# A change to a kernel

A Trainium2 kernel in raw Bass for eight cores. Each change is traced through the code before it is run; then its result is given, and at the end why.

## The inputs

From the reference program:

~~~python
D_MODEL = 1024
BATCH = 8
SEQ = 2048
DEPTH = 2
HEAD_DIM = 64
A_HEADS = 4
DILATED_PATTERNS = ((128, 1), (512, 4), (2048, 16))
WIN_BLOCK = 64
B_HEADS = 8
MLA_Q_LORA = 384
MLA_KV_LORA = 256
MLA_NOPE = 64
MLA_ROPE = 32
MLA_V = 64
ROPE_THETA = 10000.0
C_HEADS = 4
DIFF_QK = 32
DIFF_V = 64
D_FF = 2816
QUERY_BLOCK = 128
EPS = 1e-6
NEG_INF = -1e30
A_COLS = 3 * A_HEADS * HEAD_DIM
B_COLS = MLA_Q_LORA + MLA_KV_LORA + MLA_ROPE
C_COLS = 2 * (C_HEADS * 2 * DIFF_QK) + C_HEADS * DIFF_V
N_IN = A_COLS + B_COLS + C_COLS
D_MIX = A_HEADS * HEAD_DIM + B_HEADS * MLA_V + C_HEADS * DIFF_V
def setup_inputs(seed: int = 0) -> dict:
    key = jax.random.key(seed)
    ks = iter(jax.random.split(key, 32))
    f32 = jnp.float32
    def dense(shape, fan_in):
        return jax.random.normal(next(ks), shape, f32) * (fan_in ** -0.5)
    def gain(shape):
        return 1.0 + 0.02 * jax.random.normal(next(ks), shape, f32)
    return {
        "x": jax.random.normal(next(ks), (BATCH, SEQ, D_MODEL), f32),
        "positions": jnp.broadcast_to(jnp.arange(SEQ, dtype=jnp.int32), (BATCH, SEQ)),
        "ffn1_norm": gain((DEPTH, D_MODEL)),
        "ffn1_w_gate": dense((DEPTH, D_MODEL, D_FF), D_MODEL),
        "ffn1_w_up": dense((DEPTH, D_MODEL, D_FF), D_MODEL),
        "ffn1_w_down": dense((DEPTH, D_FF, D_MODEL), D_FF),
        "mix_norm": gain((DEPTH, D_MODEL)),
        "w_in": dense((DEPTH, D_MODEL, N_IN), D_MODEL),
        "mla_q_norm": gain((DEPTH, MLA_Q_LORA)),
        "mla_w_uq": dense((DEPTH, MLA_Q_LORA, B_HEADS * (MLA_NOPE + MLA_ROPE)), MLA_Q_LORA),
        "mla_kv_norm": gain((DEPTH, MLA_KV_LORA)),
        "mla_w_ukv": dense((DEPTH, MLA_KV_LORA, B_HEADS * (MLA_NOPE + MLA_V)), MLA_KV_LORA),
        "diff_lambda_q1": 0.1 * jax.random.normal(next(ks), (DEPTH, DIFF_QK), f32),
        "diff_lambda_k1": 0.1 * jax.random.normal(next(ks), (DEPTH, DIFF_QK), f32),
        "diff_lambda_q2": 0.1 * jax.random.normal(next(ks), (DEPTH, DIFF_QK), f32),
        "diff_lambda_k2": 0.1 * jax.random.normal(next(ks), (DEPTH, DIFF_QK), f32),
        "diff_head_norm": gain((DEPTH, DIFF_V)),
        "w_out": dense((DEPTH, D_MIX, D_MODEL), D_MIX),
        "ffn2_norm": gain((DEPTH, D_MODEL)),
        "ffn2_w_gate": dense((DEPTH, D_MODEL, D_FF), D_MODEL),
        "ffn2_w_up": dense((DEPTH, D_MODEL, D_FF), D_MODEL),
        "ffn2_w_down": dense((DEPTH, D_FF, D_MODEL), D_FF),
        "final_norm": gain((D_MODEL,)),
    }
~~~

## The kernel

This version passes the check below. Parts that the changes do not touch are left out, as marked.

~~~python
import math
import collections
import contextlib
import numpy as np
import ml_dtypes
import concourse.bass as bass
import concourse.mybir as mybir
from concourse.bass_utils import run_bass_kernel_spmd
F32 = mybir.dt.float32
BF16 = mybir.dt.bfloat16
F16 = mybir.dt.float16
I32 = mybir.dt.int32
# ... lines 13 to 22 left out
LAG = 3
CB = 1440
def _host_consts():
# ... lines 26 to 32 left out
    cmask = c.astype(ml_dtypes.bfloat16)
# ... lines 34 to 68 left out
class Tally:
    def __init__(self):
        self.count, self.mark, self.dry, self.sem = {}, {}, True, {}
        self.slot, self.freed = collections.defaultdict(int), set()
    def up(self, name, key, by=1):
        c = self.count[name] = self.count.get(name, 0) + by
        if self.dry:
            assert (name, key) not in self.mark, (name, key)
            self.mark[(name, key)] = c
        assert self.mark[(name, key)] == c, (name, key)
        return self.sem.get(name), by
    def free(self, s, key):
        assert self.dry or self.slot[key] == s
        self.freed.add(key)
        return self.sem.get("free%d" % s), 1
    def dma(self, name, key):
        return self.up(name, key, 16)
    def at(self, name, key):
        return 1 if self.dry else self.mark[(name, key)]
# ... lines 88 to 94 left out
        self.e, self.T, self.seen = e, T, {}
    def wait_ge(self, name, value):
        if value > self.seen.get(name, 0):
            if not self.T.dry:
                self.e.wait_ge(self.T.sem[name], value)
            self.seen[name] = value
class Slots:
    def __init__(self, T):
        self.T, self.i, self.prev, self.n = T, 0, {}, [0] * 4
    def take(self, key, s=None):
# ... lines 105 to 107 left out
        before = self.prev.get(s)
        self.prev[s] = key
        self.T.slot[key] = s
# ... lines 111 to 115 left out
def layout(arena_ap, ps, dr, out):
    t = L()
    t.dr, t.out, t.ps = dr, out, ps
    t.SL = [ps[:, i * 1024:(i + 1) * 1024] for i in range(4)]
    A = Arena(arena_ap, ARENA_WORDS)
    t.xT = A.alloc(8 * S * 4, F32).rearrange("p (c t) -> p c t", c=8)
    t.cst = A.alloc(384 * 4, F32)
    t.ones = A.alloc(128 * 2, BF16)
    t.ident = A.alloc(128 * 4, F32)
    t.col = {}
# ... lines 126 to 132 left out
        t.col[name] = n
# ... lines 134 to 143 left out
    t.diagA = z(140, 512 * 2, F16)
# ... lines 145 to 158 left out
    t.mixed = z(32, 8 * S * 2, BF16).rearrange("p (c t) -> p c t", c=8)
    t.cmask = z(56, 4096 * 2, BF16)
    t.wst = [z(128 + 6 * i, 8 * 384 * 2, BF16) for i in range(2)]
    t.PT = [z(120 + 2 * i, 1024 * 2, BF16) for i in range(4)]
# ... lines 163 to 166 left out
    t.k = [z(100 + 4 * i, S * 2, BF16) for i in range(2)]
    t.sqb = [z(92 + 2 * i, 1024 * 2, BF16) for i in range(3)]
    t.accB = z(108, 1024 * 4, F32)
    t.bcB = z(112, 1024 * 4, F32)
    t.wukv = z(116, 2 * 1024 * 2, BF16).rearrange("p (c f) -> p c f", c=2)
    t.wqc = t.wst[1].rearrange("p (c h e) -> p c h e", c=3, h=8)
    t.qA = [z(64 + 4 * i, S * 2, BF16) for i in range(2)]
    t.kA = [z(72 + 4 * i, S * 2, BF16) for i in range(2)]
    t.vA = z(80, 16 * 384 * 2, BF16).rearrange("p (k r e) -> p k r e", k=16, r=2)
    t.qC = [z(92 + 4 * i, S * 2, BF16) for i in range(2)]
    t.kC = [z(100 + 4 * i, S * 2, BF16) for i in range(2)]
    t.vC = z(108, 16 * 384 * 2, BF16).rearrange("p (k r e) -> p k r e", k=16, r=2)
    t.dist = z(0, 16 * 512 * 2, F16).rearrange("p (k q) -> p k q", k=16)
    t.acc = [z(16 + 4 * i, 1024 * 4, F32) for i in range(2)]
    t.bc = z(24, 1024 * 4, F32)
    t.oC = z(90, 512 * 4, F32)
    t.sqC = z(136, 512 * 2, BF16)
    t.rsn = z(137, 512 * 4, F32)
    t.diagC = z(139, 512 * 2, F16)
    t.wout = z(64, 8 * D * 2, BF16).rearrange("p (c f) -> p c f", c=8)
    t.gfin = z(0, D * 4, F32)
    t.yb = [z(4 + 4 * i, D * 4, F32) for i in range(4)]
    t.junk = z(20, D * 4, F32)
    t.ssq = z(24, 16 * 4, F32)
    return t
_MASK = np.asarray(_host_consts()[1]).astype(np.float32)
def b_steps():
    return [(h, qh, kt) for h in range(8) for qh in range(2) for kt in range(16)]
def ac_steps():
    seq, g = [], 0
    for kind, n in (("a", 2), ("c", 4)):
        for qc in range(4):
            kts = list(range(16))
            if kind == "a":
                kts = [kt for kt in kts if _MASK[:, qc * 512 - 128 * kt + 1920:][:, 0:512].any()]
            for u in range(n):
                seq += [(kind, qc, u, kt, g, kt == kts[0], kt == kts[-1]) for kt in kts]
                g += 1
    return seq
B_SEQ, AC_SEQ = b_steps(), ac_steps()
AC_END = {x[4]: i for i, x in enumerate(AC_SEQ) if x[6]}
AC_N = len(AC_SEQ)
UNIT_AT = {4: 0, 6: 1, 9: 2, 11: 3, 13: 4, 20: 5, 22: 6, 25: 7, 27: 8, 29: 9}
def dist_loads(kind, qc):
# ... lines 211 to 219 stand in the diff
for _l in range(DEPTH):
    STAGES += [("ffn", _l, 1), ("mix", _l, 0), ("ffn", _l, 2)]
def x_done(m, dc, th):
    l = m // 3
    if m % 3 == 1:
        return ("d", 2 * l, 1, dc, th)
    if m % 3 == 2:
        return ("wo", l, th, dc)
    return ("d", 2 * l - 1, 1, dc, th)
# ... lines 229 to 232 left out
def unit_order(first):
    return [(0, 0), (1, 0), (0, 1), (1, 1)] if first else [(0, 0), (0, 1), (1, 0), (1, 1)]
def sp_program(e, t, T):
    w = Waits(e, T)
    def loadx(tt):
        if tt >= 8:
            s = T.slot[("x", tt - 8)]
# ... lines 240 to 252 left out
    for l in range(DEPTH):
        for name, key, n in (("g1_", "ffn1_norm", 8), ("gm_", "mix_norm", 8), ("g2_", "ffn2_norm", 8),
                             ("gq_", "mla_q_norm", 3), ("gkv_", "mla_kv_norm", 2)):
            if (name, l) != ("g1_", 0):
                e.dma_start(out=cs(t, name + str(l), n), in_=t.dr[key][l].rearrange("(c p) -> p c", p=128),
                            allow_slow_non_contiguous=True).then_inc(*T.dma("cst", (name, l)))
        g64 = t.dr["diff_head_norm"][l].rearrange("(p o) -> p o", o=1)
        gd = t.col["gdh_%d" % l]
        for half in range(2):
            e.dma_start(out=t.cst[64 * half:64 * half + 64, gd:gd + 1], in_=g64,
                        allow_slow_non_contiguous=True).then_inc(*T.dma("cst", ("gdh", l, half)))
        for name, key in (("lq1_", "diff_lambda_q1"), ("lk1_", "diff_lambda_k1"),
                          ("lq2_", "diff_lambda_q2"), ("lk2_", "diff_lambda_k2")):
            e.dma_start(out=cs(t, name + str(l), 32), in_=t.dr[key][l].partition_broadcast(128),
                        allow_slow_non_contiguous=True).then_inc(*T.dma("cst", (name, l)))
    e.dma_start(out=t.diagA, in_=t.dr["c_diag"][:, 0:512]).then_inc(*T.dma("cst", "diagA"))
    e.dma_start(out=t.poski, in_=t.dr["positions"].rearrange("(t p) -> p t", p=128),
                allow_slow_non_contiguous=True).then_inc(*T.dma("cst", "all"))
    w.wait_ge("tab", T.at("tab", "sign"))
    e.dma_start(out=t.dr["i_tab"], in_=t.tab0[64:128, :]).then_inc(*T.dma("tabst", 0))
    for n in range(64):
        w.wait_ge("dist", T.at("dist", n))
        e.dma_start(out=t.dr["i_dist"][n], in_=t.dout[n % 2]).then_inc(*T.dma("dst%d" % (n % 2), n))
    def sums_out(kind, l, g, parts):
        key = ("acc", kind, l, g)
        s = T.slot[key]
        w.wait_ge("free%d" % s, T.at("free%d" % s, key))
        for i, (dst, src) in enumerate(parts):
            e.dma_start(out=dst, in_=src).then_inc(*T.dma("den", key if i == len(parts) - 1 else (key, i)))
        w.wait_ge("rcp", T.at("rcp", key))
        e.dma_start(out=t.dr["i_den"][g % 2].rearrange("(p i) -> p i", i=8), in_=t.den[g % 2]).then_inc(*T.dma("drt", key))
        w.wait_ge("drt", T.at("drt", key))
        if (kind, g) in (("b", 0), ("ac", 0)):
            return
        old = ("acc", kind, l, g - 1)
        w.wait_ge("fin", T.at("fin", old))
    for l in range(DEPTH):
        key = ("d", 2 * l, 1, 7, 1)
        w.wait_ge("full%d" % T.slot[key], T.at("full%d" % T.slot[key], key))
        w.wait_ge("tabst", T.at("tabst", 0))
        e.dma_start(out=t.tab[64:128, :], in_=t.dr["i_tab"]).then_inc(*T.dma("tabld", l))
        e.dma_start(out=t.cmask, in_=t.dr["c_mask"]).then_inc(*T.dma("cmask", l))
        for g in range(16):
            hh = g // 2 % 2
            dn = (1 - hh) * 64
            sums_out("b", l, g, [(t.den[g % 2], t.accB[dn:dn + 1, :])])
            e.dma_start(out=t.bcB[hh * 64:hh * 64 + 64, :], in_=t.dr["i_den"][g % 2].partition_broadcast(64)).then_inc(
                *T.dma("bc", ("acc", "b", l, g)))
        key = ("cv", l, 3)
        w.wait_ge("full%d" % T.slot[key], T.at("full%d" % T.slot[key], key))
        e.dma_start(out=t.diagC, in_=t.dr["c_diag"][:, 512:1024]).then_inc(*T.dma("diagC", l))
        for g in range(24):
# ... lines 305 to 307 left out
            if g < 8:
                sums_out("ac", l, g, [(d[0:64, :], a[64:65, 0:512]), (d[64:128, :], a[0:1, 512:1024])])
                for hh in range(2):
                    key = ("acc", "ac", l, g)
                    e.dma_start(out=t.bc[hh * 64:hh * 64 + 64, 0:512],
                                in_=row[hh * 512:(hh + 1) * 512].partition_broadcast(64)).then_inc(
                                    *T.dma("bc", key if hh else (key, 0)))
            else:
                hh = g % 2
                dn = (1 - hh) * 64
                sums_out("ac", l, g, [(d, a[dn:dn + 1, :])])
                e.dma_start(out=t.bc[hh * 64:hh * 64 + 64, :], in_=row.partition_broadcast(64)).then_inc(
                    *T.dma("bc", ("acc", "ac", l, g)))
    for th in range(2):
        key = ("u", 43, 1, th)
        w.wait_ge("full%d" % T.slot[key], T.at("full%d" % T.slot[key], key))
    e.dma_start(out=t.gfin, in_=t.dr["final_norm"].partition_broadcast(128)).then_inc(*T.dma("gfin", 0))
    for tt in range(16):
        s = T.slot[("y", tt)]
        w.wait_ge("free%d" % s, T.at("free%d" % s, ("y", tt)))
# ... lines 328 to 330 left out
def pool_program(e, t, T):
# ... lines 332 to 342 left out
    def load_dist(l, kind, end=4):
        for qc in range(1 if (kind, end) == ("c", 4) else 0, end):
            for j, last in dist_loads(kind, qc):
                if last is None:
                    w.wait_ge(*full(("cv", l, 3)))
                else:
                    key = ("sc", l, last)
                    w.wait_ge("free%d" % T.slot[key], T.at("free%d" % T.slot[key], key))
# ... lines 351 to 358 left out
    for kind, l, which in STAGES:
# ... lines 360 to 417 left out
def pe_program(e, t, T):
    w = Waits(e, T)
    R = Slots(T)
    st = {"np": 0, "nd": 0, "s": 0}
    def slot(key, s=None):
        s, before = R.take(key, s)
        if before is not None:
            w.wait_ge("free%d" % s, T.at("free%d" % s, before))
        return s
    def freed(key):
        s = T.slot[key]
        w.wait_ge("free%d" % s, T.at("free%d" % s, key))
# ... lines 430 to 445 left out
    def ffn(l, which):
# ... lines 447 to 449 left out
        for g, (f0, nfc) in enumerate(GROUPS):
            for p in range(nfc // 2):
# ... lines 452 to 455 left out
                first = g == 0 and p == 0
                for j, th in unit_order(first):
# ... lines 458 to 461 left out
                    for g_, nm in ((0, "g"), (1, "u")):
                        key = (nm, n_, j, th)
                        s = slot(key)
                        for c in range(8):
                            w.wait_ge("h", T.at("h", (m, th, c)))
                            for n in range(2):
                                tq = th * 2 + n
# ... lines 469 to 474 left out
            for dc in range(8):
                b = st["nd"] % 3
                w.wait_ge("wd%d" % b, T.at("wd%d" % b, st["nd"]))
# ... lines 478 to 497 left out
    def proj(key, m, wv, c0, th):
        s = slot(key)
        for c in range(8):
            w.wait_ge("h", T.at("h", (m, th, c)))
            for n in range(2):
                tq = th * 2 + n
# ... lines 504 to 528 left out
    def prep(l, h, u):
# ... lines 530 to 544 left out
        else:
            for kk in range(8):
                kt = (u - 8) * 8 + kk
# ... lines 548 to 551 left out
    def group_b(l):
        w.wait_ge("wb", T.at("wb", (l, "ukv")))
        w.wait_ge("wst1", T.at("wst1", (l, 3)))
        for key in (("cq", l, 1, 2), ("ckv", l, 1, 1)):
# ... lines 556 to 559 left out
        for i in range(256 + 2):
            if i < 256:
                h, qh, kt = B_SEQ[i]
# ... lines 563 to 573 left out
            if i >= 2:
                h, qh, kt = B_SEQ[i - 2]
# ... lines 576 to 583 left out
                ins.then_inc(*T.up("pv", ("b", l, i - 2)))
    def project_ac(l):
        m = 3 * l + 1
        R.i = 0
        for i, kind in ((4, "a"), (6, "c")):
            wv = piece(l, i, 384)
            for j, (nm, p) in enumerate((("q", 0), ("q", 1), ("k", 0))):
# ... lines 591 to 594 left out
                proj(("pj", l, kind + "k", 1, th), m, wv, 0, th)
            for k4 in range(4):
                key = (kind + "v", l, k4)
                s = slot(key)
                for kk in range(4):
                    kt = k4 * 4 + kk
                    for c in range(8):
                        ins = e.matmul(t.SL[s][:, kk * 256:(kk + 1) * 256], t.hT[:, c, kt * 128:(kt + 1) * 128],
                                       wv[:, c, 128:384], start=(c == 0), stop=(c == 7))
                ins.then_inc(*T.up("full%d" % s, key))
# ... lines 605 to 612 stand in the diff
                    for th in range(2):
                        freed(("pj", l, kind + nm, p, th))
            for k4 in range(4):
                freed((kind + "v", l, k4))
# ... lines 617 to 671 stand in the diff
        w.wait_ge("mixed", T.at("mixed", (l, 1, 1)))
        for k in range(16):
            th, dc = k // 8, k % 8
            if k == 5:
                s = slot(("nss", l, 3, 1), 3)
                head_sums(l, 3, 1, s)
            if k == 8:
                w.wait_ge("mixed", T.at("mixed", (l, 3, 1)))
            if k == 15:
                ss(m, 13)
            key = ("wo", l, th, dc)
            s = slot(key, k % 2)
            for c in range(8):
                for n in range(2):
                    ins = e.matmul(t.SL[s][:, n * 512:(n + 1) * 512], t.wout[:, c, dc * 128:(dc + 1) * 128],
                                   t.mixed[:, c, th * 1024 + n * 512:th * 1024 + (n + 1) * 512], start=(c == 0), stop=(c == 7))
# ... lines 688 to 693 left out
    transposes(0, 8)
    w.wait_ge("ones", T.at("ones", 0))
    for k in range(8):
        ss(0, k)
    for kind, l, which in STAGES:
        if kind == "ffn":
            ffn(l, which)
            continue
        R.i = 0
# ... lines 703 to 709 stand in the diff
        for c in range(8):
            freed(("d", 3, 1, c, tt // 8))
            ins = e.transpose(t.SL[s][:, c * 128:(c + 1) * 128], t.xT[:, c, tt * 128:(tt + 1) * 128], t.ident)
        ins.then_inc(*T.up("full%d" % s, ("y", tt)))
def act_program(e, t, T):
    w = Waits(e, T)
    st = {"np": 0, "k": 0}
    c_eps = cs(t, "rc", 1, 3)
    def full(key):
        s = T.slot[key]
        return s, "full%d" % s, T.at("full%d" % s, key)
    def freed(key):
        s = T.slot[key]
        w.wait_ge("free%d" % s, T.at("free%d" % s, key))
    def load(lo, hi):
        for tt in range(lo, hi):
            s, nm, v = full(("x", tt))
            w.wait_ge(nm, v)
            e.copy(t.xT[:, :, tt * 128:(tt + 1) * 128], t.SL[s].rearrange("p (c t) -> p c t", c=8)).then_inc(
                *T.free(s, ("x", tt)))
    def square(m, k):
# ... lines 731 to 736 left out
        if k >= 4:
            old = norm_items(m)[k - 4]
            w.wait_ge("ssd", T.at("ssd", (m,) + old))
        e.activation(t.sq[k % 4], t.xT[:, dc, th * 1024:(th + 1) * 1024], AF.Square).then_inc(*T.up("sq", (m, dc, th)))
    def scale(m, th):
        key = ("n", m, th)
# ... lines 743 to 745 left out
        e.activation(t.rs[:, tsl], t.SL[s], AF.Ln, bias=c_eps, scale=1.0 / D).then_inc(*T.free(s, key))
        freed(key)
        e.activation(t.rs[:, tsl], t.rs[:, tsl], AF.Exp, scale=-0.5).then_inc(*T.up("rs", (m, th)))
# ... lines 749 to 752 left out
    def ffn(l, which):
        f = 2 * l + which - 1
        m = 3 * l + (0 if which == 1 else 2)
        for g, (f0, nfc) in enumerate(GROUPS):
            for p in range(nfc // 2):
                n_ = st["np"]
                st["np"] += 1
                first = g == 0 and p == 0
                for j, th in unit_order(first):
                    if m == 0 and first and (j, th) == (0, 1):
# ... lines 763 to 767 left out
                        for l_ in range(DEPTH):
                            for nm in ("t1_", "t2_"):
                                e.activation(cs(t, nm + str(l_)), cs(t, nm + str(l_)), AF.Exp).then_inc(
# ... lines 771 to 779 left out
                    e.activation(t.sg[k % 2], t.SL[s], AF.Silu).then_inc(*T.free(s, key))
# ... lines 781 to 784 left out
    def latents(l):
        for nm, nchunk, nfeat in (("cq", 3, 384.0), ("ckv", 2, 256.0)):
            for th in range(2):
                for ci in range(nchunk):
                    s, sem, v = full((nm, l, th, ci))
                    w.wait_ge(sem, v)
                    old = (nm + "ss", l, 0) if th else (("cqss", l, 1) if nm == "ckv" else None)
                    if old:
                        w.wait_ge("full%d" % T.slot[old], T.at("full%d" % T.slot[old], old))
                    e.activation(t.sqb[ci], t.SL[s], AF.Square).then_inc(*T.up("lsq", (nm, l, th, ci)))
# ... lines 795 to 797 left out
                old = (nm, l, 0, nchunk - 1) if th else (("cq", l, 1, 2) if nm == "ckv" else None)
                if old:
                    freed(old)
                e.activation(t.bcB, t.SL[s], AF.Ln, bias=c_eps, scale=1.0 / nfeat).then_inc(*T.free(s, key))
                freed(key)
                e.activation(t.bcB, t.bcB, AF.Exp, scale=-0.5).then_inc(*T.up("lrs", (nm, l, th)))
    def group_b(l):
        for i in range(256):
            s, nm, v = full(("sb", l, i))
            w.wait_ge(nm, v)
            if i >= 4:
                w.wait_ge("pv", T.at("pv", ("b", l, i - 4)))
            e.activation(t.PT[i % 4], t.SL[s], AF.Exp).then_inc(*T.free(s, ("sb", l, i)))
    def project_ac(l):
        for kind, scl, q, k, v_ in (("a", 0.125, t.qA, t.kA, t.vA), ("c", 32.0 ** -0.5, t.qC, t.kC, t.vC)):
            for nm, p in (("q", 0), ("q", 1), ("k", 0), ("k", 1)):
                for th in range(2):
# ... lines 815 to 818 left out
                    e.activation(dst, t.SL[s], AF.Copy, scale=scl if nm == "q" else 1.0).then_inc(*T.free(s, key))
            w.wait_ge("vm", T.at("vm", (kind, l)))
            for k4 in range(4):
# ... lines 822 to 824 left out
                src = t.SL[s].rearrange("p (k r h e) -> p k r h e", k=4, r=2, h=2)
                for hv in range(2):
                    ins = e.copy(v_[:, k4 * 4:(k4 + 1) * 4, :, hv * 128:hv * 128 + 64], src[:, :, :, hv, :])
                ins.then_inc(*T.free(s, key))
    def head_scale(l, qc, p):
        key = ("nss", l, qc, p)
        s, sem, v = full(key)
        w.wait_ge(sem, v)
        e.activation(t.rsn, t.SL[s][:, 0:512], AF.Ln, bias=c_eps, scale=1.0 / 64.0).then_inc(*T.free(s, key))
# ... lines 834 to 840 stand in the diff
            if on_dve(i):
                w.wait_ge("bias", T.at("bias", (l, i)))
            else:
# ... lines 844 to 851 stand in the diff
            square(m, k)
            if k == 8:
                scale(m, 0)
            if k == 4:
                head_scale(l, 3, 1)
        square(m, 15)
        scale(m, 1)
    w.wait_ge("rc", T.at("rc", 0))
    load(0, 8)
# ... lines 861 to 865 left out
    for kind, l, which in STAGES:
        if kind == "ffn":
            ffn(l, which)
            continue
# ... lines 870 to 874 left out
    for tt in range(16):
# ... lines 876 to 880 left out
        e.activation(t.junk, t.SL[s], AF.Square, accum_out=sq_).then_inc(*T.up("ysq", tt))
        w.wait_ge("ysq", T.at("ysq", tt))
        e.activation(sq_, sq_, AF.Sqrt, bias=c_eps, scale=1.0 / D).then_inc(*T.up("yrt", tt))
def dve_program(e, t, T):
    w = Waits(e, T)
    st = {"np": 0, "k": 0}
# ... lines 887 to 890 left out
    def freed(key):
        s = T.slot[key]
        w.wait_ge("free%d" % s, T.at("free%d" % s, key))
    def tables():
# ... lines 895 to 899 left out
        for i in range(2):
            e.tensor_scalar(t.pqf[i], t.posi0[:, i * 1024:(i + 1) * 1024], 2.0 ** -10, None, ALU.mult).then_inc(
# ... lines 902 to 904 left out
        e.tensor_scalar(tab, tmp, rc[0], rc[2], ALU.mult, ALU.add).then_inc(*T.up("tab", 1))
        w.wait_ge("tab", T.at("tab", 1))
        e.tensor_scalar(pi_, tab, 1.0 / TWO_PI, None, ALU.mult).then_inc(*T.up("tab", 2))
# ... lines 908 to 910 left out
        e.scalar_tensor_tensor(tab, tmp, -TWO_PI, tab, ALU.mult, ALU.add).then_inc(*T.up("tab", 4))
        w.wait_ge("tab", T.at("tab", 4))
        e.tensor_scalar(tmp, tab, math.pi, -TWO_PI, ALU.is_gt, ALU.mult).then_inc(*T.up("tab", "gt"))
        w.wait_ge("tab", T.at("tab", "gt"))
        e.tensor_tensor(tab, tab, tmp, ALU.add).then_inc(*T.up("tab", 5))
        w.wait_ge("tab", T.at("tab", 5))
        e.tensor_scalar(tab, tab, -math.pi, math.pi, ALU.max, ALU.min).then_inc(*T.up("tab", 6))
    def distances(lo, hi):
        for n in range(lo, hi):
            qc, kt = n // 16, n % 16
            if n >= 2:
                w.wait_ge("dst%d" % (n % 2), T.at("dst%d" % (n % 2), n - 2))
            if n:
                w.wait_ge("dist", T.at("dist", n - 1))
# ... lines 925 to 927 left out
            e.scalar_tensor_tensor(t.dout[n % 2], t.ddif, -1.0, t.ddif, ALU.mult, ALU.max).then_inc(*T.up("dist", n))
    def table_signs():
        w.wait_ge("sin", T.at("sin", 0))
        e.tensor_scalar(t.tab0[64:128, :], t.tab0[64:128, :], t.cst[64:128, t.col["rc"] + 1:t.col["rc"] + 2], None,
                        ALU.mult).then_inc(*T.up("tab", "sign"))
    def lambdas():
        w.wait_ge("cst", T.at("cst", "all"))
        e.tensor_scalar(t.posk, t.poski, 2.0 ** -10, None, ALU.mult).then_inc(*T.up("posk", 0))
        last = None
        for l in range(DEPTH):
            for a, b, nm in (("lq1_", "lk1_", "t1_"), ("lq2_", "lk2_", "t2_")):
                if last:
                    w.wait_ge("lam", T.at("lam", last))
                e.tensor_tensor(t.lam, cs(t, a + str(l), 32), cs(t, b + str(l), 32), ALU.mult).then_inc(
# ... lines 942 to 944 left out
                last = (nm, l)
    def lambdas_end():
        for l in range(DEPTH):
# ... lines 948 to 951 left out
            e.tensor_scalar(cs(t, "gc_%d" % l), cs(t, "gdh_%d" % l), 1.0 - li, None, ALU.mult).then_inc(
                *T.up("lam", ("gc", l)))
    def norm(m, th):
# ... lines 955 to 957 left out
        for c in range(8):
            if m:
                freed(x_done(m, c, th))
            e.scalar_tensor_tensor(t.hT[:, c, tsl], t.xT[:, c, tsl], cs(t, gname, 1, c), t.rs[:, tsl],
                                   ALU.mult, ALU.mult).then_inc(*T.up("h", (m, th, c)))
    def ffn(l, which):
        f = 2 * l + which - 1
        m = 3 * l + (0 if which == 1 else 2)
        for g, (f0, nfc) in enumerate(GROUPS):
            for p in range(nfc // 2):
                n_ = st["np"]
                st["np"] += 1
                first = g == 0 and p == 0
# ... lines 971 to 974 left out
                for j, th in unit_order(first):
# ... lines 976 to 985 left out
                    e.tensor_tensor(t.aT[:, 2 * p + j, th * 1024:(th + 1) * 1024], t.sg[k % 2], t.SL[s],
                                    ALU.mult).then_inc(*T.free(s, key))
# ... lines 988 to 992 left out
            for dc in range(8):
                for th in range(2):
# ... lines 995 to 999 left out
                    e.scalar_tensor_tensor(xs, t.SL[s], 0.5, xs, ALU.mult, ALU.add).then_inc(*T.free(s, key))
# ... lines 1001 to 1003 left out
    def latents(l):
        for nm, nchunk, dst in (("cq", 3, t.cqn), ("ckv", 2, t.ckvn)):
            for th in range(2):
                w.wait_ge("lrs", T.at("lrs", (nm, l, th)))
                for ci in range(nchunk):
                    key = (nm, l, th, ci)
                    s = full(key)
                    e.scalar_tensor_tensor(dst[:, ci, th * 1024:(th + 1) * 1024], t.SL[s],
                                           cs(t, ("gq_%d" if nm == "cq" else "gkv_%d") % l, 1, ci), t.bcB,
                                           ALU.mult, ALU.mult).then_inc(*T.free(s, key))
        w.wait_ge("tabld", T.at("tabld", l))
        ra, rb = t.tab[0:32, 0:1024], t.tab[0:32, 1024:2048]
        for th in range(2):
# ... lines 1017 to 1020 left out
            e.tensor_tensor(rb, t.SL[s][96:128, :], t.tab[96:128, tsl], ALU.mult).then_inc(*T.free(s, key))
            freed(key)
            for i in range(2):
                e.tensor_tensor(t.k[i][64:96, tsl], ra, rb, ALU.add).then_inc(
                    *T.up("krope", (l, th) if i else (l, th, 0)))
            w.wait_ge("krope", T.at("krope", (l, th)))
    def evict(l, h, u):
# ... lines 1028 to 1032 left out
        if u < 4:
            sc = 96.0 ** -0.5
# ... lines 1035 to 1043 left out
            e.scalar_tensor_tensor(rb, o[96:128, :], sc, t.tab[96:128, tsl], ALU.mult, ALU.mult).then_inc(*done)
            w.wait_ge("pev", T.at("pev", (l, h, u)))
            e.tensor_tensor(t.q[h % 2][64:96, tsl], ra, rb, ALU.add).then_inc(*T.up("qr", (l, h, u)))
# ... lines 1047 to 1053 left out
    def recip(kind, l, g):
        key = ("acc", kind, l, g)
        w.wait_ge("den", T.at("den", key))
        e.reciprocal(t.den[g % 2], t.den[g % 2]).then_inc(*T.up("rcp", key))
    def group_b(l):
# ... lines 1059 to 1063 left out
        for i in range(256 + 14):
            if i < 256 and i // 32 < 7 and i % 32 - 1 in UNIT_AT:
                evict(l, i // 32 + 1, UNIT_AT[i % 32 - 1])
            if i >= 18 and i % 16 == 2:
                g = i // 16 - 1
                key = ("acc", "b", l, g)
                w.wait_ge("pv", T.at("pv", ("b", l, 16 * g + 15)))
                if g:
                    w.wait_ge("fin", T.at("fin", ("acc", "b", l, g - 1)))
                e.tensor_copy(t.accB, t.SL[2 + g % 2]).then_inc(*T.free(2 + g % 2, key))
            if i >= 18 and i % 16 == 5:
                recip("b", l, i // 16 - 1)
            if i >= 18 and i % 16 == 12:
                g = i // 16 - 1
                h, qh = g // 2, g % 2
                nr = slice(h % 2 * 64, h % 2 * 64 + 64)
                key = ("acc", "b", l, g)
                w.wait_ge("bc", T.at("bc", key))
                e.tensor_tensor(t.mixed[nr, 2 + h // 2, qh * 1024:(qh + 1) * 1024], t.accB[nr, :], t.bcB[nr, :],
                                ALU.mult).then_inc(*T.up("fin", key))
    def ones_v(kind, l, v):
# ... lines 1085 to 1134 stand in the diff
                w.wait_ge("dld%d" % (kt // 4), T.at("dld%d" % (kt // 4), (l, kind, qc)))
                v = t.SL[s].rearrange("p (m q) -> p m q", m=2)
                e.scalar_tensor_tensor(v, t.dist[:, kt, :].unsqueeze(1).broadcast_to([128, 2, 512]),
                                       -1024.0 * 2.0 ** (-(2 * u + 2)), v, ALU.mult, ALU.add).then_inc(
                                           *T.up("bias", (l, i)))
            if 3 <= i < AC_N + 3 and AC_SEQ[i - 3][0] == "a":
                kind, qc, u, kt = AC_SEQ[i - 3][:4]
                freed(("sc", l, i - 3))
                pt = t.PT[(i - 3) % 4].rearrange("p (h q) -> p h q", h=2)
# ... lines 1144 to 1160 stand in the diff
            xs = t.xT[:, dc, th * 1024:(th + 1) * 1024]
            s = full(key)
            e.tensor_tensor(xs, t.SL[s], xs, ALU.add).then_inc(*T.free(s, key))
    e.memset(t.ones, 1.0).then_inc(*T.up("ones", 0))
    e.memset(t.blk, 0.0).then_inc(*T.up("blk", 0))
    w.wait_ge("blk", T.at("blk", 0))
    for hh in range(2):
        ins = e.memset(t.blk[hh * 64:hh * 64 + 64, hh * 64:hh * 64 + 64], 1.0)
    ins.then_inc(*T.up("blk", 1))
    tables()
    w.wait_ge("g10", T.at("g10", 0))
    for tt in range(4, 8):
        freed(("x", tt))
    norm(0, 0)
    for kind, l, which in STAGES:
        if kind == "ffn":
            ffn(l, which)
            continue
        latents(l)
        group_b(l)
        w.wait_ge("pv", T.at("pv", ("b", l, 255)))
        ones_v("a", l, t.vA)
        w.wait_ge("fin", T.at("fin", ("acc", "b", l, 15)))
# ... lines 1184 to 1189 left out
    for tt in range(16):
# ... lines 1191 to 1197 left out
        e.scalar_tensor_tensor(t.yb[tt % 4], t.SL[s], sq_, t.gfin, ALU.mult, ALU.mult).then_inc(
            *T.free(s, ("y", tt)))
def build():
# ... lines 1201 to 1213 left out
    with contextlib.ExitStack() as es:
# ... lines 1215 to 1217 left out
        T = Tally()
        for _ in range(2):
# ... lines 1220 to 1224 left out
        T.slot = dict(T.slot)
        T.dry, T.count = False, {}
        for name in names:
            T.sem[name] = es.enter_context(nc.semaphore("s_" + name))
        with nc.Block() as block:
            @block.tensor
            def _(e):
                pe_program(e, t, T)
            @block.scalar
            def _(e):
                act_program(e, t, T)
            @block.vector
            def _(e):
                dve_program(e, t, T)
            @block.gpsimd
            def _(e):
                pool_program(e, t, T)
            @block.sync
            def _(e):
                sp_program(e, t, T)
    return nc
def kernel(**inputs):
    ident, cmask, rc, diag = _host_consts()
# ... lines 1248 to 1263 left out
~~~

## The check

Each version is built for the chip and then run in the instruction-level simulator with its race detector on. The run must end, and the outputs must be finite and agree with the reference within bounds. A version can fail by a data race, a semaphore race, a deadlock, NaN or inf, wrong values, a read of memory that it has not written, or a refusal by the build. The simulator fills memory that was never written with NaN and refuses most reads of bytes that still belong to an earlier tile.

## Change 1, to the kernel above

~~~diff
--- before.py
+++ after.py
@@ -211,9 +211,13 @@
     first = min(i for i, x in enumerate(AC_SEQ) if x[:2] == (kind, qc))
     need = sorted({x[3] // 4 for x in AC_SEQ if x[:2] == (kind, qc)})
     return [(j, max([i for i in range(first) if AC_SEQ[i][3] // 4 == j], default=None)) for j in need]
+C0 = next(i for i, x in enumerate(AC_SEQ) if x[0] == "c")
+NSS_AT = {AC_END[g] + 25: g for g in range(9, 22, 2)}
 def on_dve(i):
-    kind, _, u, kt = AC_SEQ[i][:4]
-    return kind == "c" and kt in ((3, 8, 13) if u == 0 else (1, 3, 5, 8, 10, 12, 14))
+    return i >= C0 and (i - C0) % 2 == 1
+def pair_of(g):
+    _, qc, u = AC_SEQ[AC_END[g]][:3]
+    return qc, u // 2
 def cs(t, name, n=1, off=0):
     return t.cst[:, t.col[name] + off:t.col[name] + off + n]
 STAGES = []
@@ -605,8 +609,7 @@
     def head_sums(l, qc, p, s):
         w.wait_ge("sqc", T.at("sqc", (l, qc, p)))
         e.matmul(t.SL[s][:, 0:512], t.blk, t.sqC, start=True, stop=True).then_inc(*T.up("full%d" % s, ("nss", l, qc, p)))
-    def group_ac(l):
-        nss = {AC_END[g] + 18: (AC_SEQ[AC_END[g]][1], AC_SEQ[AC_END[g]][2] // 2) for g in range(9, 23, 2)}
+    def group_a(l):
         for kind in ("a", "c"):
             for nm in ("q", "k"):
                 for p in range(2):
@@ -617,55 +620,75 @@
             w.wait_ge("vm", T.at("vm", (kind, l)))
         w.wait_ge("cst", T.at("cst", "all"))
         st["s"] = 0
-        for i in range(AC_N + LAG):
-            if i < AC_N:
+        for i in range(C0 + LAG):
+            if i < C0:
                 kind, qc, u, kt, g, first, last = AC_SEQ[i]
                 key = ("sc", l, i)
                 s = slot(key, st["s"] % 3)
                 st["s"] += 1
-                banks = [t.SL[s][:, 0:512], t.SL[s][:, 512:1024]]
                 tk, tq = slice(kt * 128, (kt + 1) * 128), slice(qc * 512, (qc + 1) * 512)
-                if kind == "a":
-                    for hh in range(2):
-                        r = slice(hh * 64, hh * 64 + 64)
-                        e.matmul(banks[hh], t.kA[u][r, tk], t.qA[u][r, tq], start=True, stop=False)
-                    w.wait_ge("dld%d" % (kt // 4), T.at("dld%d" % (kt // 4), (l, "a", qc)))
-                    for hh in range(2):
-                        h = 2 * u + hh
-                        ins = e.matmul(banks[hh], t.diagA[:, h * 128:(h + 1) * 128], t.dist[:, kt, :], start=False, stop=True)
-                else:
-                    dve = on_dve(i)
-                    for mp in range(2):
-                        r0 = u % 2 * 64 + mp * 32
-                        r = slice(r0, r0 + 32)
-                        ins = e.matmul(banks[mp], t.kC[u // 2][r, tk], t.qC[u // 2][r, tq], start=True, stop=dve)
-                    if not dve:
-                        w.wait_ge("diagC", T.at("diagC", l))
-                        w.wait_ge("dld%d" % (kt // 4), T.at("dld%d" % (kt // 4), (l, "c", qc)))
-                        for mp in range(2):
-                            ins = e.matmul(banks[mp], t.diagC[:, u * 128:(u + 1) * 128], t.dist[:, kt, :], start=False, stop=True)
+                for hh in range(2):
+                    r = slice(hh * 64, hh * 64 + 64)
+                    e.matmul(t.SL[s][:, hh * 512:(hh + 1) * 512], t.kA[u][r, tk], t.qA[u][r, tq], start=True, stop=False)
+                w.wait_ge("dld%d" % (kt // 4), T.at("dld%d" % (kt // 4), (l, "a", qc)))
+                for hh in range(2):
+                    h = 2 * u + hh
+                    ins = e.matmul(t.SL[s][:, hh * 512:(hh + 1) * 512], t.diagA[:, h * 128:(h + 1) * 128], t.dist[:, kt, :],
+                                   start=False, stop=True)
                 ins.then_inc(*T.up("full%d" % s, key))
-            if i in nss:
-                qc, p = nss[i]
-                s = slot(("nss", l, qc, p), st["s"] % 3)
-                st["s"] += 1
-                head_sums(l, qc, p, s)
             if i >= LAG:
                 kind, qc, u, kt, g, first, last = AC_SEQ[i - LAG]
                 if first:
                     slot(("acc", "ac", l, g), 3)
-                if kind == "a":
-                    w.wait_ge("msk", T.at("msk", (l, i - LAG)))
-                else:
-                    freed(("sc", l, i - LAG))
-                pt = t.PT[(i - LAG) % 4]
+                w.wait_ge("msk", T.at("msk", (l, i - LAG)))
                 for n in range(2):
-                    if kind == "a":
-                        v = t.vA[:, kt, u, n * 64:n * 64 + 128]
-                    else:
-                        v = t.vC[:, kt, u // 2, u % 2 * 64:u % 2 * 64 + 128]
-                    ins = e.matmul(t.SL[3][:, n * 512:(n + 1) * 512], v, pt[:, n * 512:(n + 1) * 512], start=first, stop=last)
+                    ins = e.matmul(t.SL[3][:, n * 512:(n + 1) * 512], t.vA[:, kt, u, n * 64:n * 64 + 128],
+                                   t.PT[(i - LAG) % 4][:, n * 512:(n + 1) * 512], start=first, stop=last)
                 ins.then_inc(*T.up("pv", ("ac", l, i - LAG)))
+    def group_c(l):
+        w.wait_ge("diagC", T.at("diagC", l))
+        def scores(i, s, start):
+            _, qc, u, kt = AC_SEQ[i][:4]
+            for mp in range(2):
+                r0 = u % 2 * 64 + mp * 32
+                r = slice(r0, r0 + 32)
+                ins = e.matmul(t.SL[s][:, mp * 512:(mp + 1) * 512], t.kC[u // 2][r, kt * 128:(kt + 1) * 128],
+                               t.qC[u // 2][r, qc * 512:(qc + 1) * 512], start=start, stop=True)
+            ins.then_inc(*T.up("full%d" % s, ("sc", l, i)))
+        for i in range(C0, AC_N + 4, 2):
+            if i < AC_N:
+                kind, qc, u, kt = AC_SEQ[i][:4]
+                s = slot(("sc", l, i), st["s"] % 3)
+                w.wait_ge("dld%d" % (kt // 4), T.at("dld%d" % (kt // 4), (l, "c", qc)))
+                for mp in range(2):
+                    e.matmul(t.SL[s][:, mp * 512:(mp + 1) * 512], t.diagC[:, u * 128:(u + 1) * 128], t.dist[:, kt, :],
+                             start=True, stop=False)
+                scores(i, s, False)
+                s = slot(("sc", l, i + 1), (st["s"] + 1) % 3)
+                scores(i + 1, s, True)
+                st["s"] += 2
+            if i in NSS_AT:
+                s = slot(("nss", l) + pair_of(NSS_AT[i]), st["s"] % 3)
+                st["s"] += 1
+                head_sums(l, *pair_of(NSS_AT[i]), s)
+            behind = [j for j in (i - 3, i - 2) if C0 <= j < AC_N]
+            for j in behind:
+                freed(("sc", l, j))
+            for mp in range(2):
+                for j in behind:
+                    _, qc, u, kt, g, first, last = AC_SEQ[j]
+                    if first and mp == 0:
+                        if g > 8:
+                            w.wait_ge("half", T.at("half", ("acc", "ac", l, g - 1)))
+                        else:
+                            freed(("acc", "ac", l, g - 1))
+                    if first and mp == 1:
+                        slot(("acc", "ac", l, g), 3)
+                    ins = e.matmul(t.SL[3][:, mp * 512:(mp + 1) * 512],
+                                   t.vC[:, kt, u // 2, u % 2 * 64:u % 2 * 64 + 128],
+                                   t.PT[j % 4][:, mp * 512:(mp + 1) * 512], start=first, stop=last)
+                    if mp == 1:
+                        ins.then_inc(*T.up("pv", ("ac", l, j)))
     def w_out(l):
         m = 3 * l + 2
         w.wait_ge("wout", T.at("wout", l))
@@ -703,7 +726,8 @@
         latents(l)
         group_b(l)
         project_ac(l)
-        group_ac(l)
+        group_a(l)
+        group_c(l)
         w_out(l)
     for tt in range(16):
         s = slot(("y", tt))
@@ -834,7 +858,6 @@
         freed(key)
         e.activation(t.rsn, t.rsn, AF.Exp, scale=-0.5).then_inc(*T.up("nrs", (l, qc, p)))
     def group_ac(l):
-        nss = {AC_END[g] + 18: (AC_SEQ[AC_END[g]][1], AC_SEQ[AC_END[g]][2] // 2) for g in range(9, 23, 2)}
         for i in range(AC_N):
             key = ("sc", l, i)
             s, nm, v = full(key)
@@ -844,8 +867,8 @@
                 w.wait_ge(nm, v)
             w.wait_ge("pv", T.at("pv", ("ac", l, i - 4) if i >= 4 else ("b", l, 252 + i)))
             e.activation(t.PT[i % 4], t.SL[s], AF.Exp).then_inc(*T.free(s, key))
-            if i in nss:
-                head_scale(l, *nss[i])
+            if i - 1 in NSS_AT:
+                head_scale(l, *pair_of(NSS_AT[i - 1]))
     def w_out(l):
         m = 3 * l + 2
         for k in range(15):
@@ -1085,50 +1108,71 @@
         for p in range(2):
             ins = e.memset(v[:, :, p, 64:128], 1.0)
         ins.then_inc(*T.up("vm", (kind, l)))
-    def final(l, g):
+    def final_a(l, g):
         kind, qc, u = AC_SEQ[AC_END[g]][:3]
         key = ("acc", "ac", l, g)
         a = t.acc[g % 2]
         w.wait_ge("bc", T.at("bc", key))
-        if kind == "a":
-            for hh in range(2):
-                nr = slice(hh * 64, hh * 64 + 64)
-                ins = e.tensor_tensor(t.mixed[nr, u, qc * 512:(qc + 1) * 512], a[nr, hh * 512:(hh + 1) * 512],
-                                      t.bc[nr, 0:512], ALU.mult)
-            ins.then_inc(*T.up("fin", key))
-            return
-        nr = slice(u % 2 * 64, u % 2 * 64 + 64)
-        e.tensor_tensor(a[nr, :], a[nr, :], t.bc[nr, :], ALU.mult).then_inc(*T.up("fin", key))
-        w.wait_ge("fin", T.at("fin", key))
-        if g >= 10 and g % 2 == 0:
-            old = AC_SEQ[AC_END[g - 1]]
-            w.wait_ge("mixed", T.at("mixed", (l, old[1], old[2] // 2)))
-        e.scalar_tensor_tensor(t.oC[nr, :], a[nr, 512:1024], t.cst[nr, t.col["nlam_%d" % l]:t.col["nlam_%d" % l] + 1],
-                               a[nr, 0:512], ALU.mult, ALU.add).then_inc(*T.up("osum", (l, g)))
-        if u % 2:
+        for hh in range(2):
+            nr = slice(hh * 64, hh * 64 + 64)
+            ins = e.tensor_tensor(t.mixed[nr, u, qc * 512:(qc + 1) * 512], a[nr, hh * 512:(hh + 1) * 512],
+                                  t.bc[nr, 0:512], ALU.mult)
+        ins.then_inc(*T.up("fin", key))
+    def final_c(l, g, step):
+        key = ("acc", "ac", l, g)
+        qc, p = pair_of(g)
+        nr = slice(g % 2 * 64, g % 2 * 64 + 64)
+        a, bc = t.acc[g % 2][nr, :], t.bc[nr, :]
+        if step == 0:
+            w.wait_ge("bc", T.at("bc", key))
+            e.tensor_tensor(a[:, 0:512], a[:, 0:512], bc[:, 0:512], ALU.mult)
+        elif step == 1:
+            e.scalar_tensor_tensor(a[:, 512:1024], a[:, 512:1024], t.cst[nr, t.col["nlam_%d" % l]:t.col["nlam_%d" % l] + 1],
+                                   bc[:, 512:1024], ALU.mult, ALU.mult).then_inc(*T.up("fin", key))
+        elif step == 2:
+            w.wait_ge("fin", T.at("fin", key))
+            if g >= 10 and g % 2 == 0:
+                w.wait_ge("mixed", T.at("mixed", (l,) + pair_of(g - 1)))
+            e.tensor_tensor(t.oC[nr, :], a[:, 0:512], a[:, 512:1024], ALU.add).then_inc(*T.up("osum", (l, g)))
+        else:
             w.wait_ge("osum", T.at("osum", (l, g)))
-            e.tensor_tensor(t.sqC, t.oC, t.oC, ALU.mult).then_inc(*T.up("sqc", (l, qc, u // 2)))
+            e.tensor_tensor(t.sqC, t.oC, t.oC, ALU.mult).then_inc(*T.up("sqc", (l, qc, p)))
     def head_norm(l, qc, p):
         w.wait_ge("nrs", T.at("nrs", (l, qc, p)))
         e.scalar_tensor_tensor(t.mixed[:, 6 + p, qc * 512:(qc + 1) * 512], t.oC, cs(t, "gc_%d" % l), t.rsn,
                                ALU.mult, ALU.mult).then_inc(*T.up("mixed", (l, qc, p)))
+    def copy_acc(l, g, half):
+        key = ("acc", "ac", l, g)
+        if half != 1:
+            if g >= 2:
+                old = ("fin", ("acc", "ac", l, g - 2)) if g < 10 else ("osum", (l, g - 2))
+                w.wait_ge(old[0], T.at(*old))
+            w.wait_ge("pv", T.at("pv", ("ac", l, AC_END[g])))
+        cols = slice(0, 1024) if half is None else slice(half * 512, half * 512 + 512)
+        ins = e.tensor_copy(t.acc[g % 2][:, cols], t.SL[3][:, cols])
+        if half == 0:
+            ins.then_inc(*T.up("half", key))
+        else:
+            ins.then_inc(*T.free(3, key))
     def group_ac(l):
-        copy = {AC_END[g] + 4: g for g in range(24)}
-        rcp = {AC_END[g] + 8: g for g in range(23)}
-        fin = {AC_END[g] + 15: g for g in range(23)}
-        hn = {AC_END[g] + 21: (AC_SEQ[AC_END[g]][1], AC_SEQ[AC_END[g]][2] // 2) for g in range(9, 23, 2)}
+        acts = collections.defaultdict(list)
+        for g in range(24):
+            end = AC_END[g]
+            if g < 8:
+                acts[end + 4].append(("copy", g, None))
+                acts[end + 8].append(("recip", g, 0))
+                acts[end + 15].append(("final_a", g, 0))
+                continue
+            acts[end + 3].append(("copy", g, 0))
+            acts[end + 4].append(("copy", g, 1))
+            if g < 23:
+                acts[end + 8].append(("recip", g, 0))
+                for step in range(3 + g % 2):
+                    acts[end + 14 + 2 * step + step // 3 * 2].append(("final_c", g, step))
+                if g % 2:
+                    acts[end + 29].append(("head_norm", g, 0))
         w.wait_ge("cmask", T.at("cmask", l))
         for i in range(AC_N + 5):
-            if i in copy:
-                g = copy[i]
-                key = ("acc", "ac", l, g)
-                w.wait_ge("pv", T.at("pv", ("ac", l, AC_END[g])))
-                if g >= 2:
-                    old = ("fin", ("acc", "ac", l, g - 2)) if g < 10 else ("osum", (l, g - 2))
-                    w.wait_ge(old[0], T.at(*old))
-                e.tensor_copy(t.acc[g % 2], t.SL[3]).then_inc(*T.free(3, key))
-            if i in rcp:
-                recip("ac", l, rcp[i])
             if i < AC_N and on_dve(i):
                 kind, qc, u, kt = AC_SEQ[i][:4]
                 s = full(("sc", l, i))
@@ -1144,17 +1188,25 @@
                 j0 = qc * 512 - 128 * kt + 1920
                 e.tensor_tensor(pt, pt, t.cmask[:, j0:j0 + 512].unsqueeze(1).broadcast_to([128, 2, 512]),
                                 ALU.mult).then_inc(*T.up("msk", (l, i - 3)))
-            if i in fin:
-                final(l, fin[i])
-            if i in hn:
-                head_norm(l, *hn[i])
+            for what, g, step in acts[i]:
+                if what == "copy":
+                    copy_acc(l, g, step)
+                elif what == "recip":
+                    recip("ac", l, g)
+                elif what == "final_a":
+                    final_a(l, g)
+                elif what == "final_c":
+                    final_c(l, g, step)
+                else:
+                    head_norm(l, *pair_of(g))
     def w_out(l):
         for k in range(16):
             th, dc = k // 8, k % 8
             if k == 1:
                 recip("ac", l, 23)
             if k == 3:
-                final(l, 23)
+                for step in range(4):
+                    final_c(l, 23, step)
             if k == 6:
                 head_norm(l, 3, 1)
             key = ("wo", l, th, dc)
~~~

### Trace

1. Hunks in the order of the diff.
- Module level: `C0`, `NSS_AT` and `pair_of` are new. `on_dve` now takes every odd offset from `C0`.
- PE: `group_ac` becomes `group_a` (steps below `C0`, same LAG of 3) and `group_c` (two steps per trip). They touch score slots 0-2, accumulator slot 3 (two banks, columns 0:512 and 512:1024), `t.PT`, semaphores `full`, `pv`, `free` and a new one, `half`.
- PE stage list: calls `group_a`, then `group_c`.
- ACT: `head_scale` moves to the trip where `i - 1 in NSS_AT`.
- DVE: `final` is split into `final_a` and a four-step `final_c`. The accumulator copy becomes `copy_acc`, whole for g < 8 and in halves for g >= 8. Actions come from `acts`. `w_out` runs the four steps for g = 23.

2. Indices. Group c has 4 query chunks of 4 units with 16 key tiles, so 256 steps, g = 8..23, and `AC_END[g] = C0 + 16*(g-7) - 1`. `AC_END[8]` is C0+15, an odd offset. `NSS_AT` keys have offset 16*(g-7)+24, which is even, so `if i in NSS_AT` can be met in `range(C0, AC_N + 4, 2)`. The largest is g = 21 at C0+248, inside 256. ACT acts at key+1, after freeing both scores of that PE trip, so the frees match the order of PE's takes.

3. Does `group_a` lose a wait? Its body keeps the `dld` and `msk` waits and the slot take. The removed branches were only for kind c. `range(C0 + LAG)` issues the last `pv` of group a before c begins, where the old loop interleaved them. Each step still has its own `up("full...")` and `up("pv", ...)`. Nothing is lost there.

4. Is the new score order legal? For an even step PE runs the diag matmul with `start=True` on each of the two banks, then `scores(i, s, False)` accumulates the K=32 product. By the Trainium skill's PSUM page the first matmul clears the bits of its bank and quadrants, and the later flagless one adds. Both write 128 output partitions and 512 columns. The odd step uses `start=True`, and DVE adds the bias in place before ACT reads. `diagC` is awaited once at the top of `group_c`, and `dld` precedes each diag matmul. This closes.

5. First c trips. At i = C0: scores C0 and C0+1 are taken, and `behind` is empty because C0-3 and C0-2 are below C0. At i = C0+2: scores C0+2 and C0+3, and `behind` is [C0]. That step is `first` with g = 8, so the branch is `freed(("acc", "ac", l, 7))`. DVE's copy of g = 7 stands at `end + 4` = C0+3, after biases C0+1 and C0+3. Score C0+3 was issued earlier in that same PE trip, and `pv` for C0-1 came from `group_a`. So the copy can run, it frees slot 3, and PE goes on to `slot(("acc", "ac", l, 8), 3)`.

6. Could the three score slots starve? At trip i, score i+1 reuses the slot of score i-2. That one is even, so it needs no bias, only exp(i-2), which waits `pv` of i-6, issued in trip i-4. Score i reuses the slot of i-3, whose bias DVE does at its step i-3 and whose exp waits `pv` of i-7, also issued earlier. No cycle from the slots in ordinary trips.

7. Middle trip where a group ends. With g = 8 ending at C0+15, the trip is i = C0+18, and `behind` = [C0+15, C0+16]. Step C0+16 has kt = 0, so `first` is true and its g is 9. The loops are `for mp in range(2): for j in behind:`, which gives this PE order:
- mp 0, j = C0+15: matmul into bank half 0, no increment;
- mp 0, j = C0+16: `w.wait_ge("half", T.at("half", ("acc", "ac", l, g - 1)))`, that is `half` for g = 8, then its matmul;
- mp 1, j = C0+15: matmul into bank half 1, then `T.up("pv", ("ac", l, C0+15))`;
- mp 1, j = C0+16: slot take, matmul, `pv` for C0+16.

8. Who raises `half` for g = 8? Only `copy_acc(l, 8, 0)`, at DVE step `end + 3` = C0+18. Before the copy, the `if half != 1:` body runs `w.wait_ge("pv", T.at("pv", ("ac", l, AC_END[g])))`, the `pv` mark of C0+15. That increment is attached to the mp 1 matmul of C0+15, which stands behind the `half` wait in PE's own stream.

9. Can either wait be dropped or met otherwise? For l = 0 this is the first use of `half`, so `Waits.seen` holds 0 and the mark is 1; the wait is emitted. DVE's previous `pv` wait was for `AC_END[7]` = C0-1, a lower mark, so this one is emitted too. `pv` is raised once per step, by PE alone, in step order. The last increment before the blocked point is C0+14, from trip C0+16 with `behind` [C0+13, C0+14]. The count is therefore one short.

10. Does PE's queue let the later matmul overtake? The Trainium skill's tensor-engine page states that only LDWEIGHTS is pulled ahead while MATMULs stay in program order. The `half` wait precedes the mp 0 matmul of C0+16, so the mp 1 matmul of C0+15 cannot pass it.

11. Do the engines reach this point? ACT's exp(C0+15) and exp(C0+16) wait `pv` of C0+11 and C0+12, issued in trip C0+14, and the bias of C0+15, done at DVE step C0+15. So both `freed` waits of PE trip C0+18 pass. DVE at C0+17 needs score C0+17, issued in trip C0+16. `final_a` for g = 7 at C0+14 needs `bc`, which follows from SP once copy 7 frees slot 3 and DVE's `recip` at C0+7 has run. DVE then comes to C0+18 and stops on `pv`; PE stops on `half`. ACT stops at exp(C0+19), whose bias DVE never reaches.

12. Remaining places. `final_c` step 0 has no increment, but step 1 on the same in-order DVE queue raises `fin`, and step 2 waits for `fin` before reading both halves. `bc` is read by steps 0 and 1 only, so SP's wait on `fin` covers the overwrite. Copy g+2 waits `osum`, raised by step 2, the last reader of `acc`. Partition ranges of `a` and `bc` match through `nr`, with u%2 equal to g%2. Reading bank half 1 while PE writes half 0 concerns different banks, and that point is not reached. The list `names` that creates the semaphores is not printed, so whether `half` is included cannot be seen and is not assumed against the change.

13. Weighing. No earlier race or illegal operand shows on the printed lines. The wait cycle of steps 7 to 9 does not depend on timing: PE needs `half` from DVE, and DVE needs a `pv` that PE issues only after that wait. It is met in the first layer at the end of group 8, before any output is stored. The forecast is a deadlock.

Verdict before the run: it deadlocks (chance of passing: 3 in 100).

### Result

The version deadlocked.

~~~text
DeadlockException: Deadlock detected!
simulate(): machine quiescent with 5 timeline(s) still parked — deadlock:
  Core 0: DVE waits for PE, PE waits for DVE.
  Core 0: DVE is stuck at I-26813 (EventSemaphore, just before kernel.py:1181): s_full2 (Sem102) is 77 and must be >= 78. PE I-6094 (Matmult, kernel.py:655) would add 1, but comes 15 instructions after I-6079, where PE is stuck; 308 more instructions would add to it.
  Core 0: PE is stuck at I-6079 (EventSemaphore, just before kernel.py:645): s_msk (Sem131) is 110 and must be >= 111. DVE I-26817 (TensorTensor, kernel.py:1189) would add 1, but comes 4 instructions after I-26813, where DVE is stuck; 113 more instructions would add to it.
  Core 0: SP is stuck at I-30230 (EventSemaphore, just before kernel.py:285): s_free3 (Sem181) is 65 and must be >= 66. ACT I-22791 (Activation, kernel.py:857) would add 1, but comes 808 instructions after I-21983, where ACT is stuck; 158 more instructions would add to it.
  Core 0: PL is stuck at I-29571 (EventSemaphore, just before kernel.py:420): s_pv (Sem106) is 366 and must be >= 368. PE I-6081 (Matmult, kernel.py:645) would add 1, but comes 2 instructions after I-6079, where PE is stuck; 881 more instructions would add to it.
  Core 0: ACT is stuck at I-21983 (EventSemaphore, just before kernel.py:869): s_full1 (Sem101) is 213 and must be >= 214. PE I-6091 (Matmult, kernel.py:655) would add 1, but comes 12 instructions after I-6079, where PE is stuck; 468 more instructions would add to it.
~~~

## Trying a fix

DVE waits at line 1181 for `s_full2` 78, PE at line 645 for `s_msk` 111. Layer 0 has raised 110 masks and 114 remain, so C0 = 112 over two layers; count 111 is mask C0-2. DVE step C0+1 biases score C0+1 before masking C0-2. The new `range(C0 + LAG)` makes PE finish group a's last three PVs, which need masks, before `group_c` issues that score; the old loop interleaved them. Reordering within DVE's step would still leave mask C0-1 behind the bias. So PE must issue the first c pair ahead of those PVs. Behind this stands the `half` cycle of steps 7 to 9: at a group's end both banks' last PV and its `pv` must precede the `half` wait.

~~~diff
--- before.py
+++ after.py
@@ -637,4 +637,6 @@
                                    start=False, stop=True)
                 ins.then_inc(*T.up("full%d" % s, key))
+            if i == C0:
+                pair_c(l, C0)
             if i >= LAG:
                 kind, qc, u, kt, g, first, last = AC_SEQ[i - LAG]
@@ -646,5 +648,5 @@
                                    t.PT[(i - LAG) % 4][:, n * 512:(n + 1) * 512], start=first, stop=last)
                 ins.then_inc(*T.up("pv", ("ac", l, i - LAG)))
-    def group_c(l):
+    def pair_c(l, i):
         w.wait_ge("diagC", T.at("diagC", l))
         def scores(i, s, start):
@@ -656,16 +658,18 @@
                                t.qC[u // 2][r, qc * 512:(qc + 1) * 512], start=start, stop=True)
             ins.then_inc(*T.up("full%d" % s, ("sc", l, i)))
+        kind, qc, u, kt = AC_SEQ[i][:4]
+        s = slot(("sc", l, i), st["s"] % 3)
+        w.wait_ge("dld%d" % (kt // 4), T.at("dld%d" % (kt // 4), (l, "c", qc)))
+        for mp in range(2):
+            e.matmul(t.SL[s][:, mp * 512:(mp + 1) * 512], t.diagC[:, u * 128:(u + 1) * 128], t.dist[:, kt, :],
+                     start=True, stop=False)
+        scores(i, s, False)
+        s = slot(("sc", l, i + 1), (st["s"] + 1) % 3)
+        scores(i + 1, s, True)
+        st["s"] += 2
+    def group_c(l):
         for i in range(C0, AC_N + 4, 2):
-            if i < AC_N:
-                kind, qc, u, kt = AC_SEQ[i][:4]
-                s = slot(("sc", l, i), st["s"] % 3)
-                w.wait_ge("dld%d" % (kt // 4), T.at("dld%d" % (kt // 4), (l, "c", qc)))
-                for mp in range(2):
-                    e.matmul(t.SL[s][:, mp * 512:(mp + 1) * 512], t.diagC[:, u * 128:(u + 1) * 128], t.dist[:, kt, :],
-                             start=True, stop=False)
-                scores(i, s, False)
-                s = slot(("sc", l, i + 1), (st["s"] + 1) % 3)
-                scores(i + 1, s, True)
-                st["s"] += 2
+            if C0 < i < AC_N:
+                pair_c(l, i)
             if i in NSS_AT:
                 s = slot(("nss", l) + pair_of(NSS_AT[i]), st["s"] % 3)
@@ -675,6 +679,6 @@
             for j in behind:
                 freed(("sc", l, j))
-            for mp in range(2):
-                for j in behind:
+            for late in (False, True):
+                for mp, j in [(mp, j) for mp in range(2) for j in behind if AC_SEQ[j][5] == late]:
                     _, qc, u, kt, g, first, last = AC_SEQ[j]
                     if first and mp == 0:
~~~

Score C0+1 now precedes the PVs that need masks C0-2 and C0-1, and its slot depends only on PVs already issued. At a group's end the old group's two PVs and `pv` come before the `half` wait, while ordinary trips keep their paired order. The slot sequence and `pv` order are unchanged. DVE then reads one bank while PE starts the other. Left-out Pool waits and the order of the normalisation steps are the remaining risk. Chance of passing: 82 in 100.

The patched version passed the check.

The pass confirms that the patched order runs to the end; no chip ran it. It cures the fault. It gives up the paired order only at a group's end. The `half` hunk had no run of its own. Both uses of "must" are too strong: DVE could do masks C0-2 and C0-1 before the bias, and an increment on the ending group's mp 0 matmul could release the first half copy.

## Why change 1 failed

A counted wait can be met only if the instruction that raises it does not stand, in its own engine's order, behind a wait that can itself be met only after this one. Before the change, PE issued the scores of trip i ahead of the product of i-3, and the first bias, at kt 3, fell after the last mask. Every wait here is an executed instruction by the code, so a chip would hang too (not run).

The trace in hindsight. The outcome was reached by a wrong cause. Step 3, "Nothing is lost there", passed over the lost interleaving that decides the case. Step 5, `pv` for C0-1 "came from `group_a`. So the copy can run", is false: `s_pv` stops at 366, 110 products into group a, and DVE never passes bias C0+1. Step 11 lets DVE reach C0+18; it stops at C0+1. Its other two stops are false as well: PE stops on `msk` inside `group_a`, not on `half`, and ACT stops at score C0, not at exp(C0+19). Step 13's "met in the first layer at the end of group 8" is therefore false. The cycle on `half` in steps 7 to 9 follows from the code, but was never reached. The patched version lacks it: at a group's end both products of the ending group, with their `pv`, precede the `half` wait.

To carry over. When an interleaved loop is split so that one phase drains before the next starts, compare each partner engine's issue order at the seam: a wait for the new phase's first product must not stand ahead of work that the drain still needs.
